# A change to a kernel

A Trainium2 kernel in raw Bass. Each change is traced through the code before it is run; then its result is given, and at the end why.

## The inputs

From the reference program:

~~~python
D_MODEL = 1024
BATCH = 1
SEQ = 512
DEPTH = 1
HEAD_DIM = 64
NSA_HEADS = 8
NSA_KV = 2
NSA_REP = NSA_HEADS // NSA_KV
RWKV_HEADS = 8
NSA_WIDTH = NSA_HEADS * HEAD_DIM
RWKV_WIDTH = RWKV_HEADS * HEAD_DIM
MIX_WIDTH = NSA_WIDTH + RWKV_WIDTH
KV_WIDTH = NSA_KV * HEAD_DIM
ROPE_DIM = HEAD_DIM // 4
ROPE_THETA = 500000.0
CMP_BLOCK = 32
CMP_STRIDE = 16
CMP_HIDDEN = 256
SEL_BLOCK = 64
SEL_TOPK = 8
WINDOW = 512
Q_BLOCK = 128
DECAY_RANK = 64
ICLR_RANK = 64
RWKV_SHIFT_WIDTH = 3 * RWKV_WIDTH + DECAY_RANK + ICLR_RANK
IN_SIZES = (NSA_WIDTH, KV_WIDTH, KV_WIDTH, KV_WIDTH, KV_WIDTH, KV_WIDTH, KV_WIDTH,
            3 * NSA_HEADS, NSA_WIDTH, RWKV_SHIFT_WIDTH, RWKV_WIDTH)
IN_WIDTH = sum(IN_SIZES)
SCALE = HEAD_DIM ** -0.5
RMS_EPS = 1e-6
GN_EPS = 64e-5
NEG_INF = -1e30
FORCE_BONUS = 1e3
DEPTH_2 = 2
CHUNK = 64
N_MIXERS = 2
MEM_LEN = 256
MEM_WIDTH = D_MODEL // 4
MEM_HEADS = 4
MEM_HEAD_DIM = MEM_WIDTH // MEM_HEADS
TOKEN_WIDTH = D_MODEL - MEM_WIDTH
GLA_HEADS = 4
def setup_inputs(seed=0):
    out = dict(first_inputs(seed))
    for name, value in second_inputs(seed + 1).items():
        if name != "x":
            out[name + "_2"] = value
    return out
def setup_inputs(seed=0):
    import zlib
    import numpy as np
    out = dict(_drawn_inputs(seed))
    spreads = {}
    factors = {'cmp_pos_k': 8.0,
     'decay_up': 8.0,
     'k_k': 3.784,
     'gn_b': 2.672,
     'mem_norm_2': 8.0,
     'gla_gate_b_2': 3.416,
     'gla_out_norm_2': 13.524,
     'mem_qk_norm_2': 8.0,
     'conv_b_2': 2.84}
    for name, (base, spread) in spreads.items():
        noise = np.random.default_rng([zlib.crc32(name.encode()), seed]).standard_normal(out[name].shape)
        drawn = base * np.exp(spread * noise) if base else spread * noise
        out[name] = __import__('jax').numpy.asarray(drawn.astype(out[name].dtype))
    for name, factor in factors.items():
        out[name] = (out[name] * factor).astype(out[name].dtype)
    return out
~~~

## The kernel

This version passes the check below. Parts that the changes do not touch are left out, as marked.

~~~python
import math
from contextlib import ExitStack
from dataclasses import dataclass
import numpy as np
import concourse.bass as bass
from concourse import mybir
F32 = mybir.dt.float32
F32R = mybir.dt.float32r
ACT = mybir.ActivationFunctionType
ALU = mybir.AluOpType
AX = mybir.AxisListType
P = 128
T = 512
# ... lines 14 to 16 left out
SLAB = 256
HD = 64
EPS = 1e-6
NEG = -1e30
# ... lines 21 to 26 left out
CMP_N, CMP_H, CMP_B, CMP_S = 31, 256, 32, 16
CH = 64
# ... lines 29 to 32 left out
TW = 768
DH = 6
GH, GK, GV = 4, 96, 192
# ... lines 36 to 47 left out
class Memory:
    def __init__(self, nc, stack, tag):
        self.nc, self.stack, self.tag = nc, stack, tag
    def sb(self, name, shape, dt=F32):
        return self.stack.enter_context(self.nc.sbuf_tensor(f"{self.tag}_{name}", shape, dt))
    def ps(self, name, shape):
        return self.stack.enter_context(self.nc.psum_tensor(f"{self.tag}_p_{name}", shape, F32))
    def sems(self, *names):
        got = [self.nc.alloc_semaphore(f"{self.tag}_{n}") for n in names]
        self.stack.callback(SPENT.extend, got)
        return got
class Shelf:
    def __init__(self, nc, tag, at):
        self.nc, self.tag, self.at = nc, tag, at
    def sb(self, name, shape, dt=F32):
        self.at = -(-self.at // 32) * 32
        t = self.nc.alloc_sbuf_tensor_at(f"{self.tag}_{name}", shape, dt, offset=self.at)
        self.at += 4 * math.prod(shape[1:])
        assert self.at <= TOP, (self.tag, name, self.at)
        return t
    def over(self, tag, at):
        return Shelf(self.nc, tag, at)
def sems(nc, tag, *names):
    got = [nc.alloc_semaphore(f"{tag}_{n}") for n in names]
    SPENT.extend(got)
    return got
# ... lines 74 to 81 left out
    for what in plan:
# ... lines 83 to 87 left out
    for what in plan:
# ... lines 89 to 98 left out
        self.s_hi, self.s_lo, self.s_mm = sems(nc, tag, "whi", "wlo", "mm")
        self.tiles, self.loaded, self.rounded, self.rested, self.limit = [], 0, 0, 0, 0
# ... lines 101 to 133 left out
    nc.tensor.matmul(acc, lhsT=left[0], rhs=right[0], start=first, stop=False)
    nc.tensor.matmul(acc, lhsT=left[0], rhs=right[1], start=False, stop=False)
    return nc.tensor.matmul(acc, lhsT=left[1], rhs=right[0], start=False, stop=last)
# ... lines 137 to 221 left out
    def __init__(self, nc, s_stop, i, ring, n0, tiles, banks, src, order, ready, x, outs, s_x, done=0):
        self.done = done
        self.nc, self.ring, self.n0, self.tiles, self.banks = nc, ring, n0, tiles, banks
        self.src, self.order, self.ready, self.x, self.outs, self.s_x = src, order, ready, x, outs, s_x
# ... lines 226 to 288 left out
        self.nc, self.ring, self.n0, self.banks, self.src, self.ready, self.free = nc, ring, n0, banks, src, ready, free
# ... lines 290 to 304 left out
        self.nc, self.ring, self.n0, self.banks, self.src, self.order = nc, ring, n0, banks, src, order
# ... lines 306 to 313 left out
    def whole(self, pe, half, pos, i, first=None):
# ... lines 315 to 343 left out
        at = {0: 3, 4: 4, 8: 5, 12: 6, 22: 7, 23: 8, 24: 9, 28: 10}
# ... lines 345 to 388 left out
class FeedForward:
    signals = ("tp", "sc", "c0", "c1", "cv", "sg", "m", "mh", "ml")
    def __init__(self, nc, signals, s_stop, i, k, ring, n_up, n_down, norm, banks, x, s_x, taps, shelf):
        self.nc, self.k, self.i, self.ring, self.n_up, self.norm, self.banks, self.x = nc, k, i, ring, n_up, norm, banks, x
# ... lines 393 to 397 left out
        src = lambda kk: (self.m_hi[:, kk, :], self.m_lo[:, kk, :])
        ready = lambda pe, kk: pe.wait_ge(self.s_ml, self.t0 + kk + 1)
        half = FT // 2
# ... lines 401 to 416 left out
    def tensor(self, pe):
        nc, ring, norm = self.nc, self.ring, self.norm
        for j in range(FT):
            n = self.n_up + 2 * j
            acc = self.banks[2 * (j % 2):2 * (j % 2) + 2]
# ... lines 422 to 446 left out
    def conv(self, dve, j):
        nc = self.nc
        acc = self.banks[2 * (j % 2):2 * (j % 2) + 2]
# ... lines 450 to 475 left out
        ring = self.ring
# ... lines 477 to 492 left out
    def scalar(self, act):
# ... lines 494 to 496 left out
        for j in range(FT):
            acc = self.banks[2 * (j % 2):2 * (j % 2) + 2]
# ... lines 499 to 519 left out
        ring = self.ring
# ... lines 521 to 534 left out
CT_G, CT_Q, CT_KC, CT_VC, CT_KS, CT_KW, CT_GN, CT_TILES = 0, 4, 8, 9, 10, 11, 12, 16
HALVES = [slice(64 * q, 64 * q + 64) for q in range(2)]
class LayerOneMemory:
    def __init__(self, nc, c):
        a, b, top = c.ring_at, c.hi_at, c.sq_at
        at = lambda tag, where, name, shape: Shelf(nc, f"l1{tag}", where).sb(name, shape)
        self.ct = at("c", top, "ct", [P, CT_TILES, T])
        self.sq, self.eg = at("q", top, "sq", [P, 2, T]), at("e", top, "eg", [P, 4, T])
        self.sw = at("w", top + 2048 * CT_GN, "sw", [P, TT, 512])
# ... lines 544 to 547 left out
        self.kv = at("k", r + 2048 * RT_WA, "kv", [P, 4, NCH, CH])
        self.cos, self.sin = at("r", r + 2048 * RT_MIX, "cos", [P, T]), at("r", r + 2048 * RT_MIX + 2048, "sin", [P, T])
# ... lines 550 to 556 left out
        f = Shelf(nc, "l1f", x)
        self.lora, self.w0, self.dsum = f.sb("lora", [P, 512]), f.sb("w0", [1, 512]), f.sb("dsum", [P, P])
# ... lines 559 to 565 stand in the diff
        self.last = at("s", s.at, "last", [P, CH])
        self.mean, self.var = s.sb("mean", [P, 32]), s.sb("var", [P, 32])
        self.abk = at("b", b, "abk", [P, 4, 4, NCH, CH])
        self.w1 = at("n", b + 16384, "w1", [P, CMP_B // 2, CMP_H])
        s = Shelf(nc, "l1a", a)
        self.av = at("a", a, "av", [P, 4, NCH, CH])
        self.sc, self.pt = s.sb("sc", [P, 32, 32]), s.sb("pt", [P, 8, P])
# ... lines 573 to 578 stand in the diff
        self.mx, self.rs = s.sb("mx", [P, 32]), s.sb("rs", [P, 32])
        self.pos, self.kc = s.sb("pos", [P, 2, CMP_B // 2]), s.sb("kc", [P, 2 * CMP_N])
        self.o = at("o", a + 20480, "o", [P, TT, 8, HD])
        s = Shelf(nc, "l1d", a + 28672)
# ... lines 583 to 600 stand in the diff
    units = [(h, t, b) for pair in range(4) for t in range(TT) for b in range(2) for h in (pair, pair + 4)]
# ... lines 602 to 614 stand in the diff
            nc, "att", "s", "m", "mx", "e", "t", "pt", "o", "r", "c", "sg", "mt", "mm", "mhi", "mlo")
        self.scan_done = self.mixed = None
    def begin(self, sp):
        m, k = self.m, self.k
# ... lines 619 to 626 stand in the diff
            sp.dma_start(m.other[64:128, kv, :], m.ct[0:64, t0, :]).then_inc(self.i_other[kv], 16)
        sp.dma_start(m.pos[:, :, :], k["cmp_pos"]).then_inc(self.i_pos, 16)
        for i in range(4):
# ... lines 630 to 635 stand in the diff
        c = slice(4 * i, 4 * i + 4)
        sp.dma_start(self.m.w1[:, c, :], self.k["w1v" if kv else "w1k"][:, c, :]).then_inc(self.i_w1[i], 16)
    def sync(self, sp):
        for what, n, i in self.order:
            if what == "hidden" and n == 0:
                sp.wait_ge(self.s_h, i + 1)
                self.load(sp, 1, i)
            yield
    def gpsimd(self, pool):
# ... lines 645 to 656 stand in the diff
                pool.wait_ge(self.s_mhi, n + 1)
                nc.gpsimd.tensor_tensor(self.lo[:, n, :], m.ct[:, CT_GN + n, :], self.hi[:, n, :].bitcast(F32), ALU.subtract
                                        ).then_inc(self.s_mlo, 1)
            yield
# ... lines 661 to 681 stand in the diff
            if what == "hidden":
                self.hidden(pe, n, i)
            if what == "lift":
                pe.wait_ge(self.s_plain, n + 1)
# ... lines 686 to 689 left out
                mm.then_inc(self.s_ht, 1)
            if what == "keys":
                pe.wait_ge(self.s_hid, 1)
                pe.wait_ge(self.i_w2, 32)
# ... lines 694 to 697 left out
            if what == "values":
                pe.wait_ge(self.s_hid, 2)
                pe.wait_ge(self.s_gate, 1)
# ... lines 701 to 707 left out
            if what == "scores" and n == 0:
                pe.wait_ge(self.s_kc, 1)
                pe.wait_ge(self.s_hid, 2)
                for h in range(4):
                    for t in range(TT):
                        c = (4 * h + t) * 32
                        for q, rows in enumerate(HALVES):
                            mm = nc.tensor.matmul(b[q][:, c:c + CMP_N], lhsT=m.ct[rows, CT_Q + h, t * P:t * P + P],
                                                  rhs=m.kc[rows, q * CMP_N:q * CMP_N + CMP_N], start=True, stop=True)
# ... lines 717 to 730 stand in the diff
                        mm = nc.tensor.matmul(b[t][:, HD * h:HD * h + HD], lhsT=m.pt[rows, h, :], rhs=m.vc[rows, h // 4, :],
                                              start=True, stop=True)
                mm.then_inc(self.s_o, 1)
# ... lines 734 to 743 left out
    def hidden(self, pe, kv, i):
        m = self.m
        if i == 0:
            pe.wait_ge(self.s_xp, 4 * kv + 4)
        pe.wait_ge(self.i_w1[i], 16 * kv + 16)
# ... lines 749 to 751 left out
        mm.then_inc(self.s_h, 1)
    def unit(self, pe, n):
        nc, m, b, N = self.nc, self.m, self.b, 64
        if n < N and n % 2 == 0:
            h, t, kind = self.units[n]
            if n == 0:
                pe.wait_ge(self.s_rot, 6)
                pe.wait_ge(*self.values)
# ... lines 760 to 786 left out
    def scalar(self, act):
        nc, m, b, N = self.nc, self.m, self.b, 64
        for what, n, i in self.order:
            if what == "gates":
                act.wait_ge(*self.projected)
                nc.scalar.activation(m.gt[:, :], m.rt[0:24, RT_GL, :], ACT.Sigmoid).then_inc(self.s_gs, 1)
                nc.scalar.activation(m.ct[:, CT_GN:CT_GN + 4, :], m.ct[:, CT_GN:CT_GN + 4, :], ACT.Silu).then_inc(self.s_sg, 1)
            if what == "plain":
                act.wait_ge(self.s_h, 4 * n + 4)
                nc.scalar.activation(m.plain[:, n, :], b[n][0:2 * CMP_N, 0:CMP_H], ACT.Copy).then_inc(self.s_plain, 1)
            if what == "lift":
                act.wait_ge(self.s_ht, n + 1)
                nc.scalar.activation(m.hid[:, n, :, :], b[n][:, CMP_H:CMP_H + 4 * CMP_N].rearrange("p (a c) -> p a c", a=2),
                                     ACT.Silu).then_inc(self.s_hid, 1)
            if what == "softmax":
                act.wait_ge(self.s_d, 4)
                nc.scalar.activation(m.sc[:, :, 0:CMP_N], m.sc[:, :, 0:CMP_N], ACT.Exp, scale=HD ** -0.5).then_inc(self.s_e, 1)
            if what == "unit":
                u = n - 2
                if 0 <= u < N:
                    w = P * (self.units[u][1] + 1)
                    act.wait_ge(self.s_at, u + 1)
# ... lines 809 to 811 left out
                if n < N:
# ... lines 813 to 815 left out
                        act.wait_ge(self.s_at, n - 3)
                    nc.scalar.activation(m.pr[:, n % 4, 0:w], b[n % 2][:, 0:w], ACT.Exp, bias=m.amx[:, n:n + 1],
                                         accum_out=m.ars[:, n:n + 1]).then_inc(self.s_ae, 1)
            if what == "turn":
                act.wait_ge(self.s_tr, n + 1)
                nc.scalar.activation(m.pt[:, 4 * n:4 * n + 4, :], self.b[2 + n][:, :].rearrange("p (h q) -> p h q", h=4), ACT.Copy
                                     ).then_inc(self.s_pt, 1)
            if what == "mix":
                if n == 0:
                    act.wait_ge(*self.scan_done)
                act.wait_ge(self.s_m, n + 1)
                nc.scalar.activation(self.hi[:, n, :], m.ct[:, CT_GN + n, :], ACT.Copy).then_inc(self.s_mhi, 1)
# ... lines 828 to 835 stand in the diff
                                           ).then_inc(self.s_gate, 1)
            if what == "inputs":
                self.inputs(dve, n)
            if what == "keys":
                dve.wait_ge(self.s_zero, 2)
                dve.wait_ge(self.s_kv, 1)
                self.nc.vector.tensor_copy(self.m.kc[:, :], self.b[2][:, 0:2 * CMP_N]).then_inc(self.s_kc, 1)
            if what == "values":
# ... lines 844 to 848 left out
                ins.then_inc(self.s_kc, 1)
            if what == "scores":
                self.masked(dve, n)
            if what == "softmax":
                self.softmax(dve)
            if what == "read":
                dve.wait_ge(self.s_o, 1)
                for t in range(2 * n, 2 * n + 2):
                    self.nc.vector.tensor_tensor(
                        self.m.o[:, t, :, :], self.b[t][:, :].rearrange("p (h d) -> p h d", d=HD),
                        self.m.rs[:, :].rearrange("p (h t) -> p h t", t=TT)[:, :, t].unsqueeze(2).broadcast_to([P, 8, HD]),
# ... lines 860 to 862 left out
            if what == "mix":
                dve.wait_ge(self.s_mt, n + 1)
                dve.wait_ge(self.s_sg, 1)
# ... lines 866 to 892 stand in the diff
            for half, rows in enumerate(HALVES):
                g = 1 - half if cross else half
                src = m.other[rows, kv, :] if cross else m.ct[rows, CT_KC + kv, :]
                ap = bass.AP(tensor=src.tensor, offset=src.offset + half, ap=[src.ap[0], [CMP_S, CMP_N], [2, CMP_B // 2]])
                self.nc.vector.tensor_tensor(
                    m.xp[rows, kv, g, :, :], ap, m.pos[rows, kv, :].unsqueeze(1).broadcast_to([64, CMP_N, CMP_B // 2]),
                    ALU.add).then_inc(self.s_xp, 1)
    def masked(self, dve, half):
        nc, m, C = self.nc, self.m, CMP_N
        if half == 0:
            dve.wait_ge(self.i_ma, 16)
            dve.wait_ge(self.i_mm, 16)
        dve.wait_ge(self.s_cs, 1)
# ... lines 906 to 914 left out
    def softmax(self, dve):
        nc, m, C = self.nc, self.m, CMP_N
        dve.wait_ge(self.s_e, 1)
        nc.vector.tensor_reduce(m.rs[:, :], m.sc[:, :, 0:C], AX.X, ALU.add).then_inc(self.s_n, 1)
# ... lines 919 to 929 left out
    def weights(self, dve, n):
# ... lines 931 to 942 left out
        if 0 <= u < N:
            h, t, kind = self.units[u]
            if u % 2 == 0:
# ... lines 946 to 948 left out
                nc.vector.tensor_tensor(m.ars[:, u:u + 2], m.ars[:, u:u + 2],
                                        m.gates[:, t, 3 * h + 1 + kind:3 * h + 14 + kind:12], ALU.mult).then_inc(self.s_ar, 1)
# ... lines 951 to 956 left out
class Recurrent:
    order = [("low", 0, 0)] + [("decays", i, 0) for i in range(4)] + [("rates", i, 0) for i in range(4)]
# ... lines 959 to 961 left out
    features = len(order)
# ... lines 963 to 978 left out
    def __init__(self, nc, k, m, col, banks, hi, lo, sparse, s_in, projected):
        self.nc, self.k, self.m, self.col, self.b, self.hi, self.lo, self.sparse = nc, k, m, col, banks, hi, lo, sparse
        self.s_in, self.projected = s_in, projected
        self.i_lora, self.i_w0, self.i_ds, self.i_sm, self.i_la = sems(nc, "rf", "ilora", "iw0", "ids", "ism", "ila")
        (self.s_d, self.s_mix, self.s_th, self.s_w, self.s_sw, self.s_a, self.s_aa, self.s_sq, self.s_ss, self.s_max, self.s_ln,
         self.s_en, self.s_key, self.s_rk, self.s_g, self.s_eg, self.s_bs, self.s_fin) = sems(
            nc, "rf", "d", "mix", "th", "w", "sw", "a", "aa", "sq", "ss", "max", "ln", "en", "key", "rk", "g", "eg",
            "bs", "fin")
        (self.s_t, self.s_tc, self.s_p, self.s_pc, self.s_mb, self.s_lg, self.s_gc, self.s_dd, self.s_z, self.s_wv,
         self.s_dz) = sems(nc, "rc", "t", "tc", "p", "pc", "mb", "g", "gc", "dd", "z", "w", "dz")
        (self.s_pre, self.s_prec, self.s_as, self.s_rhs, self.s_pu, self.s_u, self.s_ds, self.s_s1, self.s_tmp, self.s_st,
         self.s_y, self.s_yc) = sems(nc, "rs", "pre", "prec", "as", "rhs", "pu", "u", "ds", "s1", "tmp", "st", "y", "yc")
# ... lines 991 to 999 left out
        for what, n, i in self.order:
# ... lines 1001 to 1008 left out
        for what, n, i in self.order:
# ... lines 1010 to 1017 left out
        for what, n, i in self.order:
# ... lines 1019 to 1117 left out
    def turn(self, pe, n):
        m, i = self.m, n % 4
        src = m.rt[:, (RT_V, RT_B, RT_K)[n // 4] + i, :]
# ... lines 1121 to 1129 left out
    def pair(self, pe, n):
        m = self.m
        which, i, c0 = n // 8, n // 2 % 4, 4 * (n % 2)
        src = m.rt[:, (RT_B if which == 0 else RT_K) + i, :]
        if n >= 2:
            pe.wait_ge(self.s_pc, n - 1)
        for c in range(4):
            cs = slice((c0 + c) * CH, (c0 + c + 1) * CH)
# ... lines 1138 to 1187 left out
        for what, n, i in self.order:
# ... lines 1189 to 1277 left out
        for what, n, i in self.order:
# ... lines 1279 to 1569 left out
        self.hi, self.lo, self.sq, self.rows, self.r1, self.rstd, self.banks = hi, lo, sq, rows, r1, rstd, banks
# ... lines 1571 to 1599 left out
        nc.scalar.activation(self.rows, self.rows, ACT.Exp, scale=-0.5).then_inc(self.s_row, 1)
# ... lines 1601 to 1671 left out
        self.row, self.lv = shelf.sb("row", [DH, REL]), shelf.sb("lv", [1, 2, 2, HD])
# ... lines 1673 to 1677 left out
        (self.i_t, self.i_b, self.i_l, self.s_b, self.s_row, self.s_d, self.s_pl, self.s_e, self.s_end, self.s_flat) = sems(
            nc, tag, "it", "ib", "il", "b", "row", "d", "pl", "e", "end", "flat")
# ... lines 1680 to 1688 left out
        src = bass.AP(tensor=self.flat.tensor, offset=h * REL, ap=[[0, P], [1, REL]])
# ... lines 1690 to 1692 left out
        src = bass.AP(tensor=self.line.tensor, offset=h * P * REL + P - 1, ap=[[REL - 1, P], [1, T]])
# ... lines 1694 to 1754 left out
    def __init__(self, nc, tag, k, tiles, gain, s_in, at, s_g, sq, bank, bank_free, sq_free=None, gains=None):
        self.sq_free, self.gains = sq_free, gains
        self.nc, self.k, self.tiles, self.gain, self.s_in, self.at, self.s_g = nc, k, tiles, gain, s_in, at, s_g
# ... lines 1758 to 1769 left out
        nc.scalar.activation(flat, flat, ACT.Exp, scale=-0.5).then_inc(self.s_r, 1)
# ... lines 1771 to 1941 left out
class DiffAttention:
    units = [(h, t) for h in range(DH) for t in range(TT)]
    order = [("squares", 0), ("query", 0), ("roots", 0)]
# ... lines 1945 to 1961 left out
        self.sq, self.sc, self.pt, self.o, self.hi, self.lo = sq, sc, pt, o, hi, lo
# ... lines 1963 to 1973 left out
    def width(self, t):
# ... lines 1975 to 2003 left out
        for what, n in self.order[a:b]:
# ... lines 2005 to 2055 left out
        for i, (what, n) in enumerate(self.order[a:b], a):
# ... lines 2057 to 2121 left out
        for what, n in self.order[a:b]:
# ... lines 2123 to 2148 left out
    def combine(self, dve, n):
        nc, N = self.nc, len(self.units)
        if n < N:
# ... lines 2152 to 2155 left out
            if t == 0:
                dve.wait_ge(self.bias.s_strip[h], 16)
                nc.vector.memset(self.strip[0:64, h % 3, T - 64:T], NEG).then_inc(self.s_g, 1)
# ... lines 2159 to 2172 left out
        if 0 <= u < N:
            h, t = self.units[u]
            w = self.width(t)
            dve.wait_ge(self.s_e, 2 * u + 2)
# ... lines 2177 to 2185 left out
        if 0 <= u < N:
            h, t = self.units[u]
            dve.wait_ge(self.s_o, u + 1)
# ... lines 2189 to 2196 left out
        for what, n in self.order[a:b]:
# ... lines 2198 to 2204 left out
class Job:
# ... lines 2206 to 2210 left out
    base: int
    width: int
    outs: list
    by: object
    waits: list
    fresh: bool
class Projection:
    def __init__(self, nc, signals, ring, banks, nd=0, na=0, held=()):
        self.nc, self.ring, self.banks = nc, ring, banks
        self.s_evd, self.s_eva = signals
        self.jobs, self.held, self.turn, self.nd, self.na = [], dict(held), 0, nd, na
        self.seen = []
    def fresh(self, src, base):
        new = (id(src), base) not in self.seen
        self.seen.append((id(src), base))
        return new
    def take(self, count, done):
        b = [(self.turn + i) % len(self.banks) for i in range(count)]
        self.turn += count
        waits = [self.held[i] for i in b if i in self.held]
        for i in b:
            self.held[i] = done
        return [self.banks[i] for i in b], waits
    def features(self, n, src, base, width, outs, row):
        self.nd += len(outs)
        banks, waits = self.take(len(outs), (self.s_evd, self.nd))
        self.jobs.append(Job(n, len(outs), "features", banks, src, base, width, outs, row, waits,
                             self.fresh(src, base)))
        return self.nd
    def tokens(self, n, src, base, tiles, out, col):
        assert n % 2 == 0
        self.na += tiles
        banks, waits = self.take(tiles // 2, (self.s_eva, self.na))
        self.jobs.append(Job(n, 2, "tokens", banks, src, base, tiles, out, col, waits, self.fresh(src, base)))
        return self.na
    def tensor(self, pe):
        nc, ring = self.nc, self.ring
        for job in self.jobs:
# ... lines 2249 to 2252 left out
            if job.kind == "features":
                for j in range(KD):
# ... lines 2255 to 2259 left out
                    if j == KD - 1:
                        mm.then_inc(ring.s_mm, job.count)
                    if job.count == 2 or j % 2:
                        yield
            else:
                for t in range(job.width):
                    c = slice(t * P, t * P + P)
                    acc = job.banks[t // 2][:, (t % 2) * SLAB:(t % 2) * SLAB + SLAB].rearrange("p (a c) -> p a c", a=2)
                    for j in range(KD):
                        hi, lo = job.src.pair(job.base + j)
                        mm = product(nc, acc, (hi[:, c], lo[:, c]), ring.moving(n, j), j == 0, j == KD - 1)
                        if t == job.width - 1 and j == KD - 1:
                            mm.then_inc(ring.s_mm, 2)
                        if j % (2 * job.width // 2) == job.width - 1:
                            yield
    def evacuate(self, dve, job, guard):
        for b, out in enumerate(job.outs):
            sem, at, row = job.by
            dve.wait_ge(self.ring.s_mm, job.n + job.count)
            dve.wait_ge(sem, at)
            guard(dve, job.n + b)
            self.nc.vector.tensor_tensor(out, job.banks[b][:, 0:job.width], row, ALU.mult).then_inc(self.s_evd, 1)
            yield
    def vector(self, dve, guard, before=()):
        work = iter(before)
        for job in self.jobs:
            for q in range(4 * job.count):
# ... lines 2287 to 2293 left out
    def copy(self, act, job):
        sem, at, col = job.by
        act.wait_ge(self.ring.s_mm, job.n + 2)
# ... lines 2297 to 2304 left out
        for job in self.jobs:
# ... lines 2306 to 2312 left out
        for job in self.jobs:
# ... lines 2314 to 2318 left out
        for job in self.jobs:
# ... lines 2320 to 2337 left out
    order = [("load", 0, 0), ("gates", 0, 0), ("silu", 0, 0), ("sums", 0, 0), ("decay", 0, 0), ("scores", 0, 0), ("turn", 0, 0)]
    after = {1: [0, 1, 2], 3: [3, 4, 5]}
# ... lines 2340 to 2352 left out
class GatedLinear:
    order = gated_order()
    def __init__(self, nc, tag, k, s, over, t_over, la_over, small, qk, s_evd, qk_at, vt, s_eva, v_at, r_at, gated, hi, lo, banks, gain, norm, memory,
                 begin):
        self.nc, self.k, self.qk, self.s_evd, self.qk_at = nc, k, qk, s_evd, qk_at
# ... lines 2358 to 2360 left out
        self.banks, self.gain, self.norm, self.memory, self.begin = banks, gain, norm, memory, begin
# ... lines 2362 to 2364 left out
        self.t1 = Shelf(nc, "t1", s.at).sb("x", [P, TT, GH * GK])
        self.eg, self.ieg = s.sb("eg", [GK, 2, T]), s.sb("ieg", [GK, T])
        self.qe = t_over.sb("qe", [GK, 2, T])
        gate = Shelf(nc, "gate", t_over.at)
        self.gw, self.gb = gate.sb("w", [P, GH * GK]), gate.sb("b", [P, GH * GK])
        self.ke = t_over.sb("ke", [GK, 2, T])
        s.at = max(s.at, t_over.at)
# ... lines 2372 to 2374 left out
        self.i_in = sems(nc, tag, "igw", "igb", "ipre", "ipast", "ifut")
        (self.s_z, self.s_ab, self.s_ex, self.s_ln, self.s_la, self.s_g, self.s_eg, self.s_v, self.s_s, self.s_sc, self.s_st,
         self.s_kt, self.s_kc, self.s_ms, self.s_o, self.s_kv, self.s_f, self.s_oc, self.s_q, self.s_l, self.s_r, self.s_on,
         self.s_sg, self.s_tr, self.s_m, self.s_mhi, self.s_mlo) = sems(
# ... lines 2379 to 2383 left out
        for what, h, i in self.order[a:b]:
# ... lines 2385 to 2394 left out
        for what, h, i in self.order[a:b]:
# ... lines 2396 to 2404 left out
        for what, h, i in self.order[a:b]:
# ... lines 2406 to 2420 left out
    def gates(self, pe):
# ... lines 2422 to 2443 left out
    def scores(self, pe, h):
# ... lines 2445 to 2453 left out
    def turn(self, pe, h):
# ... lines 2455 to 2472 left out
    def read(self, pe, h, f):
# ... lines 2474 to 2500 left out
    def scalar(self, act, a, b):
        nc = self.nc
        for what, h, i in self.order[a:b]:
# ... lines 2504 to 2512 left out
            if what == "silu":
                act.wait_ge(self.s_evd, self.r_at[h])
                tiles = self.gated[:, 4 * h:min(4 * h + 4, 6), :]
# ... lines 2516 to 2560 left out
        for what, h, i in self.order[a:b]:
# ... lines 2562 to 2584 left out
        nc, scale = self.nc, GK ** -0.5
# ... lines 2586 to 2614 left out
    def step(self, dve, h, i):
        nc = self.nc
        ends = self.eg[:, h % 2, :].rearrange("p (c t) -> p c t", t=CH)
        for c in range(2 * i, min(2 * i + 2, NCH - 1)):
            kv = (self.Y, self.Z)[c % 2][0:GK, 0:GV]
# ... lines 2620 to 2634 left out
        self.ring_at, self.ring = at, Ring(nc, tag, s)
# ... lines 2636 to 2640 left out
        self.at = at + -(-(s.at - at) // 512) * 512
# ... lines 2642 to 2659 left out
def run(nc, ring, base, plan, dense, side, begin=None, end=None):
# ... lines 2661 to 2684 left out
    def __init__(self, proj, rows, ff, slots=(), s_slot=None, opening=()):
        self.proj, self.rows, self.ff, self.slots, self.s_slot = proj, rows, ff, dict(slots), s_slot
# ... lines 2687 to 2694 left out
        proj = self.proj
# ... lines 2696 to 2703 left out
    def vector(self, dve, before=()):
        proj, rows = self.proj, self.rows
# ... lines 2706 to 2724 left out
    def __init__(self, proj, rows, ff, slots=(), s_slot=None, opening=()):
# ... lines 2726 to 2779 left out
class Upper:
# ... lines 2781 to 2789 left out
    def norm(self, i, gain, bank, s_x, x_at, free_at, col_bank=None, direct=False):
# ... lines 2791 to 2804 left out
def second_layer(u, kt1, vt1):
# ... lines 2806 to 2821 left out
    sc, pad = s.sb("sc", [P, 3, 2, T]), s.sb("pad", [P, 64])
# ... lines 2823 to 2842 left out
    row, mcol = (opening.s_r, 1, m_rstd[:, :]), (opening.s_col, 1, m_col)
# ... lines 2844 to 2846 left out
    row, tcol = (before.s_rstd, 1, c.rstd[:, :]), (before.s_col, 1, c.col)
# ... lines 2848 to 2866 left out
    row, mcol = (opening.s_r, 1, m_rstd[:, :]), (opening.s_col, 1, m_col)
# ... lines 2868 to 2905 left out
def third_layer(u, low, kt1, vt1, at_k1, at_v1):
# ... lines 2907 to 2911 left out
    over = Shelf(nc, "l3s", s.at)
# ... lines 2913 to 2919 left out
    row, tcol = (before.s_rstd, 3, c.rstd[:, :]), (before.s_col, 2, c.col)
# ... lines 2921 to 2926 left out
    def values(n, i):
# ... lines 2928 to 2949 left out
    s_g, = sems(nc, "mk1", "g")
# ... lines 2951 to 2981 left out
def upper_layers(nc, banks, c, k, a, col, x, kt1, vt1, out, base):
# ... lines 2983 to 2986 left out
    s_out, = sems(nc, "x", "out")
# ... lines 2988 to 2997 left out
class Constants:
    def __init__(self, nc, k, a, x, cols):
        self.nc, self.k, self.a, self.x, self.cols = nc, k, a, x, cols
        self.i_cols, self.i_ident, self.i_causal, self.i_heads, self.s_ones = sems(nc, "all", "cols", "ident", "causal", "heads",
                                                                                 "ones")
        self.i_x = list(sems(nc, "all", *(f"x{j}" for j in range(KD))))
# ... lines 3004 to 3026 left out
def first_layer(nc, k, a, col, cols, x, c, m, banks):
# ... lines 3028 to 3030 left out
    norm = Gained(nc, sems(nc, "n1", *Gained.signals), 0, k, x, col(C_NORM), c.hi, c.lo, m.sq, None, m.rstd, S[0], constants.i_x,
                  None, None, 0, m.col, S[3][:, 292:296], 0, True)
    proj = Projection(nc, sems(nc, "p1", "evd", "eva"), ring, D4)
    row = (norm.s_rstd, 1, m.rstd[:, :])
    n = ring.add(a["w_in1"])
    def features(tiles):
        nonlocal n
        for t in tiles:
            proj.features(n, norm, 0, T, [t], row)
            n += 1
    gated = {}
    features([m.rt[:, j, :] for j in P1_ORDER])
    features([m.ct[:, j, :] for j in [CT_KC, CT_VC, CT_KS, CT_KW, *range(CT_Q, CT_Q + 4)]])
    values = proj.tokens(n, norm, 0, TT, m.vt[:, :, :], (norm.s_col, 1, m.col))
    n += 2
    over = n
    features([m.ct[:, j, :] for j in [*range(CT_G, CT_G + 4), *range(CT_GN, CT_GN + 4)]])
    ring.add(a["w_out1"])
    c1 = {n: col(i, 13) for n, i in (("mu", C_MU), ("a0", C_A0), ("k_k", C_KK), ("k_a", C_KA), ("r_k", C_RK),
                                     ("gn_w", C_GW), ("gn_b", C_GB))}
# ... lines 3051 to 3057 stand in the diff
            dve.wait_ge(recurrent.s_fin, 4)
    opening = [0, 0, 1] * 4 + [1] * 4 + [0] + [1] * 2 + [0]
    first = ([0] + [1] * 4) * recurrent.early
    chunks, tail, keys = recurrent.early, recurrent.tail, sparse.order.index(("keys", 0, 0))
# ... lines 3062 to 3064 left out
    head = Head(nc, ring, over + 8, D4, lambda kk: (c.hi[:, kk, :], c.lo[:, kk, :]),
                lambda pe, kk: pe.wait_ge(sparse.s_mlo, kk + 1), (sparse.s_m, 4))
    with nc.Block() as block:
        @block.sync
        def _(sp):
# ... lines 3070 to 3079 left out
            sp.wait_ge(sparse.s_ac, 64)
# ... lines 3081 to 3135 left out
def build(nc, a, out):
    with ExitStack() as st:
# ... lines 3138 to 3151 left out
        with ExitStack() as st1:
            p = Memory(nc, st1, "all")
            banks = [p.ps(f"bank{i}", [P, 512]) for i in range(8)]
            base = first_layer(nc, k, a, col, cols, x, c, m1, banks)
# ... lines 3156 to 3158 left out
def shape_constants():
# ... lines 3160 to 3179 left out
    c["last"] = np.concatenate([(i // 64 == j // 64) & (i // 32 == 0) & (j // 32 == 1)] * 2).astype(f)
    pos = np.arange(T, dtype=np.float64)
    half = HD // 8
    inv = (np.float32(500000.0) ** (-np.arange(half, dtype=f) / f(half))).astype(f)
# ... lines 3184 to 3197 stand in the diff
    c["cmp_mask"] = seen.astype(f)
    c["cmp_maskadd"] = np.where(seen, 0.0, 8 * NEG).astype(f)
    c["past"] = (same & (s <= t)).astype(np.uint32)
    c["future"] = (same & (s > t)).astype(np.uint32)
    rel = np.arange(REL) - T + 1
    n = np.abs(rel)
    large = 8 + (np.log(np.maximum(n, 1).astype(f) / f(8)) / f(math.log(128 / 8)) * f(8)).astype(np.int32)
    bucket = np.where(rel > 0, 16, 0) + np.where(n < 8, n, np.minimum(large, 15))
# ... lines 3206 to 3215 left out
def tiles(w, cols):
# ... lines 3217 to 3223 left out
def lay_out(a):
# ... lines 3225 to 3263 left out
    gate = lambda j: [r(2 * kq + TW + P * j, 2 * kq + TW + P * j + P)]
# ... lines 3265 to 3291 left out
~~~

## The check

Each version is built for the chip and then run in the instruction-level simulator with its race detector on. The run must end, and the outputs must be finite and agree with the reference within bounds. A version can fail by a data race, a semaphore race, a deadlock, NaN or inf, wrong values, a read of memory that it has not written, or a refusal by the build. The simulator fills memory that was never written with NaN and refuses most reads of bytes that still belong to an earlier tile.

## Change 1, to the kernel above

~~~diff
--- before.py
+++ after.py
@@ -559,7 +559,6 @@
         self.rstd, self.col = f.sb("rstd", [P, T]), f.sb("col", [P, TT])
         self.t1, self.t2 = at("n", x, "t1", [P, 2, T]), at("n", x + 4096, "t2", [P, 2, T])
         self.pr = at("n", x, "pr", [P, 4, T])
-        self.plain = at("n", x, "plain", [2 * CMP_N, 2, CMP_H])
         self.en, self.vtok = at("f", x + 8192, "en", [P, 4, T]), at("n", x + 8192, "vtok", [P, 4, NCH, CH])
         s = Shelf(nc, "l1c", x + 16384)
         self.amx, self.ars, self.g_end = s.sb("amx", [P, 64]), s.sb("ars", [P, 64]), s.sb("gend", [P, 4, NCH])
@@ -573,6 +572,7 @@
         self.apt = at("n", s.at, "apt", [P, 2, T])
         self.other = s.sb("other", [P, 2, T])
         self.mb = at("a", s.at, "mb", [P, 2, NCH, CH])
+        self.plain = at("n", s.at, "plain", [2 * CMP_N, 2, CMP_H])
         self.s, self.s1, self.tmp = s.sb("s", [P, 2, 4, CH]), s.sb("s1", [P, 4, CH]), s.sb("tmp", [P, 4, CH])
         self.gt, self.gates = s.sb("gt", [24, T]), s.sb("gates", [P, TT, 24])
         self.mask_add, self.mask = s.sb("maskadd", [P, TT, 32]), s.sb("mask", [P, TT, 32])
@@ -583,18 +583,20 @@
         self.g = at("g", s.at, "g", [P, 2, NCH, CH])
         self.rhs, self.u = s.sb("rhs", [P, 2, 4, CH]), s.sb("u", [P, 2, 4, CH])
         self.w2, self.hid = s.sb("w2", [P, 2, 2, P]), s.sb("hid", [P, 2, 2, 2 * CMP_N])
-        self.swap, self.vc = s.sb("swap", [P, P]), s.sb("vc", [P, 2, HD])
+        self.vc = s.sb("vc", [P, 2, HD])
+        self.turned = [Shelf(nc, f"l1t{i}", where).sb("turned", [P, T])
+                       for i, where in enumerate((a + 4096, a + 6144, *range(a + 20480, a + 28672, 2048)))]
         self.xp = at("x", a + 36864, "xp", [P, 2, 2, CMP_N, CMP_B // 2])
         self.z, self.y = at("z", a + 36864, "z", [P, 4, NCH, CH]), at("y", a + 36864, "y", [P, 4, NCH, CH])
     def kr(self, rows, i, cs):
         return self.rt[rows, i:i + 5:4, cs]
 class Sparse:
     jobs = [CT_KS, CT_KW, CT_Q, CT_Q + 1, CT_Q + 2, CT_Q + 3]
-    order = [("rope", 0, 0), ("rope", 1, 0), ("gates", 0, 0), ("inputs", 0, 0), ("inputs", 1, 0)]
+    order = [("gates", 0, 0), ("inputs", 0, 0), ("inputs", 1, 0), ("rope", 0, 0), ("rope", 1, 0)]
     order += [("hidden", 0, i) for i in range(4)] + [("plain", 0, 0), ("hidden", 1, 0), ("hidden", 1, 1), ("lift", 0, 0)]
     order += [("hidden", 1, 2), ("hidden", 1, 3), ("plain", 1, 0), ("keys", 0, 0), ("lift", 1, 0)]
-    order += [("values", 0, 0), ("scores", 0, 0), ("scores", 1, 0), ("rope", 2, 0), ("softmax", 0, 0),
-              ("rope", 3, 0), ("turn", 0, 0), ("rope", 4, 0), ("turn", 1, 0), ("rope", 5, 0), ("read", 0, 0), ("read", 1, 0)]
+    order += [("values", 0, 0), ("scores", 0, 0), ("scores", 1, 0), ("rope", 2, 0), ("rope", 3, 0), ("softmax", 0, 0),
+              ("rope", 4, 0), ("turn", 0, 0), ("rope", 5, 0), ("turn", 1, 0), ("read", 0, 0), ("read", 1, 0)]
     order += [("unit", n, 0) for n in range(67)]
     order += [("mix", j, 0) for j in range(4)]
     n = len(order)
@@ -602,13 +604,14 @@
     def __init__(self, nc, k, m, banks, hi, lo, projected, values):
         self.nc, self.k, self.m, self.b, self.hi, self.lo = nc, k, m, banks, hi, lo
         self.projected, self.values = projected, values
-        self.i_cos, self.i_sin, self.i_swap, self.i_pos, self.i_w2, self.i_ma, self.i_mm = sems(
-            nc, "nsa", "icos", "isin", "iswap", "ipos", "iw2", "ima", "imm")
+        self.i_cos, self.i_sin, self.i_pos, self.i_w2, self.i_ma, self.i_mm = sems(
+            nc, "nsa", "icos", "isin", "ipos", "iw2", "ima", "imm")
+        self.i_turned = sems(nc, "nsa", *(f"iturned{i}" for i in range(6)))
         self.i_other = sems(nc, "nsa", "iother0", "iother1")
         self.i_w1 = sems(nc, "nsa", "iw10", "iw11", "iw12", "iw13")
-        (self.s_sw, self.s_t1, self.s_t2, self.s_rot, self.s_gs, self.s_gt, self.s_gate, self.s_xp, self.s_h, self.s_plain, self.s_ht, self.s_hid,
+        (self.s_blank, self.s_t1, self.s_t2, self.s_rot, self.s_gs, self.s_gt, self.s_gate, self.s_xp, self.s_h, self.s_plain, self.s_ht, self.s_hid,
          self.s_kv, self.s_kc, self.s_zero, self.s_cs, self.s_d, self.s_mx, self.s_e, self.s_n, self.s_tr, self.s_pt, self.s_co,
-         self.s_o) = sems(nc, "nsa", "sw", "t1", "t2", "rot", "gs", "gt", "gate", "xp", "h", "plain", "ht", "hid", "kv", "kc", "zero", "cs",
+         self.s_o) = sems(nc, "nsa", "blank", "t1", "t2", "rot", "gs", "gt", "gate", "xp", "h", "plain", "ht", "hid", "kv", "kc", "zero", "cs",
                           "d", "mx", "e", "n", "tr", "pt", "co", "o")
         (self.s_as, self.s_am, self.s_amx, self.s_ae, self.s_at, self.s_apt, self.s_ao, self.s_ar, self.s_ac, self.s_sg,
          self.s_mt, self.s_m, self.s_mhi, self.s_mlo) = sems(
@@ -619,8 +622,6 @@
         sp.wait_ge(*self.mixed)
         sp.dma_start(m.cos[:, :], k["cos"]).then_inc(self.i_cos, 16)
         sp.dma_start(m.sin[:, :], k["sin"]).then_inc(self.i_sin, 16)
-        sp.wait_ge(*self.slot_free)
-        sp.dma_start(m.swap[:, :], k["swap"]).then_inc(self.i_swap, 16)
         sp.wait_ge(*self.projected)
         for kv, t0 in ((0, CT_KC), (1, CT_VC)):
             sp.dma_start(m.other[0:64, kv, :], m.ct[64:128, t0, :]).then_inc(self.i_other[kv], 16)
@@ -630,6 +631,11 @@
             self.load(sp, 0, i)
         sp.dma_start(m.w2[:, 0, :, :], k["w2k"]).then_inc(self.i_w2, 16)
         sp.dma_start(m.w2[:, 1, :, :], k["w2v"]).then_inc(self.i_w2, 16)
+        sp.wait_ge(self.s_blank, 6)
+        for n, tile in enumerate(self.jobs):
+            for r0 in (0, HD):
+                for a, b in ((r0, r0 + 8), (r0 + 8, r0)):
+                    sp.dma_start(m.turned[n][a:a + 8, :], m.ct[b:b + 8, tile, :]).then_inc(self.i_turned[n], 16)
         sp.dma_start(m.mask_add[:, :, :], k["cmp_maskadd"]).then_inc(self.i_ma, 16)
         sp.dma_start(m.mask[:, :, :], k["cmp_mask"]).then_inc(self.i_mm, 16)
     def load(self, sp, kv, i):
@@ -645,12 +651,11 @@
         nc, m = self.nc, self.m
         for what, n, i in self.order:
             if what == "rope":
-                pool.wait_ge(self.s_t1, n + 1)
-                pool.wait_ge(self.s_t2, n + 1)
-                nc.gpsimd.tensor_tensor(m.ct[:, self.jobs[n], :], m.t1[:, n % 2, :], m.t2[:, n % 2, :], ALU.add
-                                        ).then_inc(self.s_rot, 1)
+                self.rope(pool, n)
             if what == "gates":
                 pool.wait_ge(*self.projected)
+                for turned in m.turned:
+                    nc.gpsimd.memset(turned[:, :], 0.0).then_inc(self.s_blank, 1)
                 nc.gpsimd.memset(m.vc[:, :, :], 0.0).then_inc(self.s_zero, 1)
                 nc.gpsimd.memset(m.sc[:, :, :], 0.0).then_inc(self.s_zero, 1)
             if what == "mix":
@@ -661,21 +666,9 @@
     def tensor(self, pe):
         nc, m, k, b = self.nc, self.m, self.k, self.b
         for what, n, i in self.order:
-            if what == "rope":
-                if n == 0:
-                    pe.wait_ge(*self.projected)
-                    pe.wait_ge(self.i_swap, 16)
-                if n == 2:
-                    pe.wait_ge(self.s_kc, 1)
-                if n == 3:
-                    pe.wait_ge(self.s_kc, 2)
-                if n >= 4:
-                    pe.wait_ge(self.s_pt, n - 3)
-                nc.tensor.matmul(b[2 + n % 2][:, :], lhsT=m.swap[:, :], rhs=m.ct[:, self.jobs[n], :], start=True, stop=True
-                                 ).then_inc(self.s_sw, 1)
             if what == "gates":
+                pe.wait_ge(*self.projected)
                 pe.wait_ge(self.s_gs, 1)
-                pe.wait_ge(self.s_t2, 2)
                 for t in range(TT):
                     mm = nc.tensor.transpose(b[3][:, 24 * t:24 * t + 24], m.gt[:, t * P:t * P + P], k["ident"][0:24, 0:24])
                 mm.then_inc(self.s_gt, 1)
@@ -717,14 +710,13 @@
                 mm.then_inc(self.s_cs, 1)
             if what == "turn":
                 pe.wait_ge(self.s_n, 5)
-                pe.wait_ge(self.s_t2, 3 + n)
+                pe.wait_ge(self.s_kc, 1 + n)
                 for h in range(4 * n, 4 * n + 4):
                     mm = nc.tensor.transpose(b[2 + n][:, (h % 4) * P:(h % 4) * P + P],
                                              m.sc[:, 4 * h:4 * h + 4, :].rearrange("p t c -> p (t c)"), k["ident"][:, :])
                 mm.then_inc(self.s_tr, 1)
             if what == "read" and n == 0:
                 pe.wait_ge(self.s_pt, 2)
-                pe.wait_ge(self.s_t2, 6)
                 for h in range(8):
                     for t in range(TT):
                         rows = slice(32 * t, 32 * t + 32)
@@ -828,8 +820,6 @@
             yield
     def vector(self, dve):
         for what, n, i in self.order:
-            if what == "rope":
-                self.rope(dve, n)
             if what == "gates":
                 dve.wait_ge(self.s_gt, 1)
                 self.nc.vector.tensor_copy(self.m.gates[:, :, :], self.b[3][:, 0:96].rearrange("p (t c) -> p t c", t=TT)
@@ -866,27 +856,29 @@
                 g = self.m.ct[:, CT_GN + n, :]
                 self.nc.vector.tensor_tensor(g, self.b[n][:, :], g, ALU.mult).then_inc(self.s_m, 1)
             yield
-    def rope(self, dve, n):
-        nc, m = self.nc, self.m
+    def rope(self, pool, n):
+        nc, m, x = self.nc, self.m, self.m.ct[:, self.jobs[n], :]
         scale = 1.0 if n < 2 else HD ** -0.5
         if n == 0:
-            dve.wait_ge(*self.projected)
-            dve.wait_ge(self.i_cos, 16)
-            dve.wait_ge(self.i_sin, 16)
+            pool.wait_ge(self.i_cos, 16)
+            pool.wait_ge(self.i_sin, 16)
+        pool.wait_ge(self.i_turned[n], 64)
         if n >= 2:
-            dve.wait_ge(self.s_rot, n - 1)
+            pool.wait_ge(self.s_rot, n - 1)
+        nc.gpsimd.scalar_tensor_tensor(out=m.t1[:, n % 2, :], in0=x, scalar=scale, in1=m.cos[:, :],
+                                       op0=ALU.mult, op1=ALU.mult).then_inc(self.s_t1, 1)
+        nc.gpsimd.scalar_tensor_tensor(out=m.t2[:, n % 2, :], in0=m.turned[n][:, :], scalar=scale, in1=m.sin[:, :],
+                                       op0=ALU.mult, op1=ALU.mult).then_inc(self.s_t2, 1)
+        pool.wait_ge(self.s_t1, n + 1)
+        pool.wait_ge(self.s_t2, n + 1)
         if n == 2:
-            dve.wait_ge(self.s_hid, 2)
-        nc.vector.scalar_tensor_tensor(out=m.t1[:, n % 2, :], in0=m.ct[:, self.jobs[n], :], scalar=scale, in1=m.cos[:, :],
-                                       op0=ALU.mult, op1=ALU.mult).then_inc(self.s_t1, 1)
-        dve.wait_ge(self.s_sw, n + 1)
-        nc.vector.scalar_tensor_tensor(out=m.t2[:, n % 2, :], in0=self.b[2 + n % 2][:, :], scalar=scale, in1=m.sin[:, :],
-                                       op0=ALU.mult, op1=ALU.mult).then_inc(self.s_t2, 1)
+            pool.wait_ge(self.s_cs, 1)
+        nc.gpsimd.tensor_tensor(x, m.t1[:, n % 2, :], m.t2[:, n % 2, :], ALU.add).then_inc(self.s_rot, 1)
     def inputs(self, dve, kv):
         m = self.m
         if kv == 0:
             dve.wait_ge(self.i_pos, 16)
-            dve.wait_ge(self.s_rot, 2)
+            dve.wait_ge(*self.projected)
         for cross in range(2):
             if cross:
                 dve.wait_ge(self.i_other[kv], 32)
@@ -3051,7 +3043,6 @@
     projected = (proj.s_evd, proj.nd)
     sparse = Sparse(nc, k, m, D4, c.hi, c.lo, projected, (proj.s_eva, values))
     recurrent = Recurrent(nc, k, m, c1, S, c.hi, c.lo, sparse, proj.s_evd, projected)
-    sparse.slot_free = (ring.s_mm, over + 6)
     sparse.scan_done, sparse.mixed = (recurrent.s_pre, 8), (recurrent.s_fin, 4)
     def guard(dve, n):
         if n >= over:
@@ -3184,14 +3175,8 @@
     ang = (pos.astype(f)[None, :] * inv[:, None]).astype(f)
     cos, sin = np.ones((HD, T), f), np.zeros((HD, T), f)
     cos[:half] = cos[half:2 * half] = np.cos(ang)
-    sin[:half] = sin[half:2 * half] = np.sin(ang)
+    sin[:half], sin[half:2 * half] = -np.sin(ang), np.sin(ang)
     c["cos"], c["sin"] = np.tile(cos, (2, 1)), np.tile(sin, (2, 1))
-    swap = np.zeros((P, P), f)
-    for b in (0, HD):
-        for d in range(half):
-            swap[b + half + d, b + d] = -1.0
-            swap[b + d, b + half + d] = 1.0
-    c["swap"] = swap
     tok = np.arange(T).reshape(TT, P).T
     end = np.arange(32) * CMP_S + CMP_B - 1
     seen = (end[None, None, :] <= tok[:, :, None]) & (np.arange(32) < CMP_N)
~~~

### Trace

1. The hunks in order.
 - Hunk 1: removes `plain` from address x, where it shared bytes with `t1`.
 - Hunk 2: puts `plain` at `s.at` in the `l1a` shelf, over `mb` and `s`.
 - Hunk 3: drops `swap`; adds six `turned` [P, T] tiles at a+4096, a+6144 and a+20480 to a+26624. Order: gates and inputs now precede rope 0 and 1; ropes 2 and 3 precede softmax.
 - Hunk 4: semaphores `i_turned[0..5]` and `s_blank` replace `i_swap` and `s_sw`.
 - Hunks 5, 6: SP drops the swap load and `slot_free` wait; waits `s_blank` 6, then issues 24 DMAs from `ct` to `turned`.
 - Hunk 7: Pool runs `rope` and six memsets.
 - Hunks 8, 9: PE loses the swap matmul, its waits and the `s_t2` waits in gates, turn and read; turn gets `s_kc` 1+n.
 - Hunks 10, 11: DVE loses rope; Pool rope reads `turned`, and rope 2 waits `s_cs` 1; inputs waits `projected`.
 - Hunks 12, 13: `slot_free` goes; the first sine rows become negative and `swap` goes.

2. Are the rope values the same? The old matrix had `swap[b + half + d, b + d] = -1.0`, so output row d was minus row d+8, and row d+8 was plus row d. The new DMA with (a, b) = (0, 8) puts `ct` rows 8..15 in `turned` rows 0..7, times -sin; (8, 0) puts rows 0..7 in 8..15, times +sin. `half` is HD//8 = 8. The pairs at 64 are alike. Other rows are zero from the memset and meet sine 0. The numbers agree.

3. Semaphore counts. Each tile gets 2 x 2 = 4 DMAs of 16, and `pool.wait_ge(self.i_turned[n], 64)` asks for all 64. Each tile has its own semaphore, so one tile's DMAs cannot fill another's count. Blank: six memsets give 6, and SP waits for 6 before any DMA overwrites them.

4. Does a cycle arise? Pool memsets need only `projected`. SP has issued `other`, `pos`, the w1 loads and w2 before waiting on `s_blank`. Rope 2 on Pool waits `s_cs` 1, from PE scores, which needs `s_kc` 1 and `s_hid` 2; keys and values on DVE need `s_zero`, raised before the ropes. No printed wait leads back to rope 2 from there. PE unit 0 waits `s_rot` 6, reached after rope 5. No cycle shows.

5. Pool's own hazards. `t1` and `t2` go into the add after `wait_ge(self.s_t1, n + 1)` and the `s_t2` wait. Reuse of half n % 2 waits `s_rot` n-1: rope 2 waits 1, rope 5 waits 4. The add rewrites `ct` after the t1 read and after the DMA of the same tile. Rewriting CT_Q waits for the compressed scores' read through `s_cs` 1. All operands are in SBUF. The Trainium skill does not say whether Pool refuses `scalar_tensor_tensor`; this stays a small build risk.

6. PSUM banks. Gates uses b[3] after `projected`. Keys in b[2] and values in b[3] are evacuated with `s_kc` 1 and 2, and turn n waits 1+n before overwriting b[2+n]. That substitution is sound now that no swap matmul uses the banks.

7. Where do the `turned` tiles lie? In shelf `l1a` from a: `sc` is 32 x 32 x 4 = 4096 bytes, a to a+4096; `pt` is 8 x 128 x 4 = 4096 bytes, a+4096 to a+8192. So `turned[0]` and `turned[1]` are exactly `pt`. `other` runs to 12288; `s`, `s1`, `tmp` to 16384; `gt` and `gates` to 18816; the masks to 19840; `mx`, `rs`, `pos` and `kc` end at 20472. `o` is `at("o", a + 20480, ...)`, 4 x 8 x 64 x 4 = 8192 bytes, to a+28672. So `turned[2..5]` are exactly `o[:, 0]` to `o[:, 3]`.

8. What orders the ACT write of `pt` after Pool's reads of `turned[0]` and `turned[1]`? ACT turn waits `s_tr` n+1. PE turn waits `s_n` 5 and `s_kc` 1+n. `s_n` begins in DVE softmax after `s_e` from ACT exp; the exp waits `s_d` 4 from masked, which waits `s_cs`. Scores read `m.kc` and Q tiles, not the roped CT_KS or CT_KW. Pool enters through `s_zero`, raised by memsets before rope 0. SP issues the mask loads after the `turned` DMAs, but issue proves neither their completion nor Pool's reads. No printed link orders rope 0 or 1 before the write.

9. What orders the DVE write of `o` after ropes 2 to 5? DVE read waits `s_o` 1. PE read now waits only `s_pt` 2; the diff deletes `pe.wait_ge(self.s_t2, 6)`. That wait had covered bank reads, and it would also have proved all six `turned` reads done. `s_pt` 2 comes from both turns, whose `s_t2` 3+n waits are gone too. So with `s_pt` at 2, nothing printed forces Pool past rope 2. Can DVE's program order stand in? No: rope left DVE, so the old order of rope 5 before read on that queue is gone.

10. Is the window real? Ropes 2 to 5 are twelve Pool operations of 512 elements, starting at `s_cs`. The skill's GPSIMD page gives about 2.6 cycles per element for a two-input operation, over 1.1 µs each, so about 13 µs. Masked, exp, softmax, eight transposes and the read's small matmuls run beside them from the same `s_cs`. The sequences are comparable in length, and no edge joins them. `s_rot` 6 protects units only, and the units come after read.

11. Could an unseen line close it? Parts of masked, softmax and the lines after the `o` write are left out. Those parts are unchanged and were written when DVE did the rope itself; none is assumed to hold a new `s_rot` wait.

12. `plain` at a+12288 spans 2048 bytes, the whole of state `s`. Whether the recurrent scan or `mb` is live between plain 0 and lift 1 lies in left-out lines. Moving the writes of `xp` earlier, at the address it shares with `z` and `y`, is likewise undecidable here. Both could add races. `swap` has no remaining reader in the printed code.

13. Weighing. Arithmetic, counts and banks hold. Unordered pairs are Pool's `turned[2..5]` reads against DVE's `o` writes, and Pool's `turned[0..1]` reads against ACT's `pt` writes. If the write wins, values would also be wrong, but the detector meets the missing order first. The forecast is a data race, with a build refusal of the Pool operation as a lesser chance.

Verdict before the run: it fails with a data race (chance of passing: 17 in 100).

### Result

The version was refused by the build.

~~~text
ValueError: I-6279: Engine Pool is invalid for TensorScalarPtr instruction. Must be DVE. A scalar_tensor_tensor runs only on the Vector engine (DVE), and the compiler refuses the program. Use nc.vector.scalar_tensor_tensor
  line 3122, in _: laid(second, one, two)
  line 89, in laid: next(dense if what else side, None)
  line 654, in gpsimd: self.rope(pool, n)
  line 868, in rope: nc.gpsimd.scalar_tensor_tensor(out=m.t1[:, n % 2, :], in0=x, scalar=scale, in1=m.cos[:, :],
~~~

## Trying a fix

The build reached `rope` on Pool and refused its first `nc.gpsimd.scalar_tensor_tensor`, the write of `m.t1`; the `m.t2` line has the same form and would be refused next. Change 1 moved both from DVE. `tensor_tensor` is already used on Pool, but it carries no `scale`. A repair with `tensor_tensor` on Pool must therefore supply the factor 1/8 elsewhere. Roped keys and roped queries meet in one product, so both tables can carry `HD ** -0.25`: its square is `HD ** -0.5`, and compressed scores read Q before rope. This needs no further tile or Pool operation. Steps 8 and 9 also found missing orders: `turned[0..1]` are `pt` and `turned[2..5]` are `o`. PE must wait for `s_t2` 2 before turn and `s_t2` 6 before read, so that `s_tr` and `s_o` carry those reads to ACT and DVE.

~~~diff
--- before.py
+++ after.py
@@ -712,4 +712,5 @@
                 pe.wait_ge(self.s_n, 5)
                 pe.wait_ge(self.s_kc, 1 + n)
+                pe.wait_ge(self.s_t2, 2)
                 for h in range(4 * n, 4 * n + 4):
                     mm = nc.tensor.transpose(b[2 + n][:, (h % 4) * P:(h % 4) * P + P],
@@ -717,4 +718,5 @@
                 mm.then_inc(self.s_tr, 1)
             if what == "read" and n == 0:
+                pe.wait_ge(self.s_t2, 6)
                 pe.wait_ge(self.s_pt, 2)
                 for h in range(8):
@@ -859,5 +861,4 @@
     def rope(self, pool, n):
         nc, m, x = self.nc, self.m, self.m.ct[:, self.jobs[n], :]
-        scale = 1.0 if n < 2 else HD ** -0.5
         if n == 0:
             pool.wait_ge(self.i_cos, 16)
@@ -866,8 +867,6 @@
         if n >= 2:
             pool.wait_ge(self.s_rot, n - 1)
-        nc.gpsimd.scalar_tensor_tensor(out=m.t1[:, n % 2, :], in0=x, scalar=scale, in1=m.cos[:, :],
-                                       op0=ALU.mult, op1=ALU.mult).then_inc(self.s_t1, 1)
-        nc.gpsimd.scalar_tensor_tensor(out=m.t2[:, n % 2, :], in0=m.turned[n][:, :], scalar=scale, in1=m.sin[:, :],
-                                       op0=ALU.mult, op1=ALU.mult).then_inc(self.s_t2, 1)
+        nc.gpsimd.tensor_tensor(m.t1[:, n % 2, :], x, m.cos[:, :], ALU.mult).then_inc(self.s_t1, 1)
+        nc.gpsimd.tensor_tensor(m.t2[:, n % 2, :], m.turned[n][:, :], m.sin[:, :], ALU.mult).then_inc(self.s_t2, 1)
         pool.wait_ge(self.s_t1, n + 1)
         pool.wait_ge(self.s_t2, n + 1)
@@ -3177,5 +3176,5 @@
     cos[:half] = cos[half:2 * half] = np.cos(ang)
     sin[:half], sin[half:2 * half] = -np.sin(ang), np.sin(ang)
-    c["cos"], c["sin"] = np.tile(cos, (2, 1)), np.tile(sin, (2, 1))
+    c["cos"], c["sin"] = np.tile(cos * f(HD ** -0.25), (2, 1)), np.tile(sin * f(HD ** -0.25), (2, 1))
     tok = np.arange(T).reshape(TT, P).T
     end = np.arange(32) * CMP_S + CMP_B - 1
~~~

In `rope` Pool then runs only `tensor_tensor`, and the two table factors multiply to 1/8 with a small float32 rounding difference. The waits order all six `turned` reads before `pt` and `o` are written; Pool reaches each count without needing turn or read, so no cycle arises. The remaining risks are the new places of `plain` over `s` and `mb`, and the early memsets of `turned` beside `av`, whose uses lie partly in left-out lines. Chance of passing: 66 in 100.

The patched version passed the check.

The run confirms that the build accepts the Pool multiplies and that the scaled tables stay within bounds; the version was not run on a chip. It cures the refusal. The `s_t2` waits came in the same patch, so their need is not proven alone. "PE must wait" is too strong: waits before the ACT and DVE writes would also do. PE's place also makes its transposes and matmuls wait for rope. The try calls the early memsets of `turned` "beside `av`"; in fact `turned[0]` and `turned[1]` lie over the second half of `av`, which spans a to a+8192. That this is safe, and that `plain` may lie over `s` and `mb`, rests on left-out lines and on the check having passed.

## Why change 1 failed

The deciding rule comes from the message: `scalar_tensor_tensor` runs on DVE alone. Before the change both calls stood on `nc.vector`, and Pool did only the `tensor_tensor` add. There were no `turned` tiles then, so rope had no reads of them to order against the writes of `pt` and `o`.

Moving the factor is sound if the roped queries and roped keys are used only in their product; the compressed scores read Q before rope and take their own `HD ** -0.5` in the exp. The lines that read the roped keys are left out, so for them the passing check is the evidence.

On a chip. The build refuses this version, so no program exists and nothing reaches a chip.

The trace in hindsight. Step 5 went wrong. It closed the question whether Pool accepts `scalar_tensor_tensor` as "a small build risk", and on that question checked only that the operands lie in SBUF. Step 13 then forecast a data race and ranked the refusal as the lesser chance, so the verdict named the wrong failure. The printed code gave a warning: in the shown lines of the passing kernel this instruction appears only on `nc.vector`, while Pool issues `memset` and `tensor_tensor`. A refusal by the build precedes any run, so it deserved to be weighed first.

Steps 8 and 9 named a second fault: `pt` and `o` overwrite `turned` with no printed order against Pool's reads. No run shows that race, since the failing version was never executed. The patched version orders both pairs, with `s_t2` 2 before PE's turn and `s_t2` 6 before PE's read.

Step 10 says that ropes 2 to 5 are twelve Pool operations starting at `s_cs`. The two multiplies of rope 2 come before `pool.wait_ge(self.s_cs, 1)`, so ten follow it. Steps 7 and 12 also missed that `turned[0]` and `turned[1]` lie over `av`.

To carry over. When a change moves an instruction from DVE to Pool, settle first whether Pool accepts that instruction, as here it refuses `scalar_tensor_tensor`, before weighing races. If a scale factor must move to make it legal, follow it into every other reader of the tile or table that now carries it.
